# A change to a kernel

A Trainium2 kernel in raw Bass. Each change is traced through the code before it is run; then its result is given, and at the end why.

## The inputs

From the reference program:

~~~python
D_MODEL = 1024
BATCH = 1
SEQ = 256
DEPTH = 2
DEC_BATCH = 8
DEC_SEQ = 8
PAST_LEN = 2048
PAGE_SIZE = 128
PLE_DIM = 256
W_POOL = 512
POOL_WINDOWS = (2, 4, 8, 16)
N_POOL_GROUPS = 4
POOL_GROUP = W_POOL // N_POOL_GROUPS
POOL_BUF = max(POOL_WINDOWS) - 1
W_SCONV = 512
SCONV_K = 3
W_CCONV = 512
CCONV_K = 31
D_FF = 2816
N_BRANCH = 3
IN_COLS = W_POOL + 3 * W_SCONV + 2 * W_CCONV + N_BRANCH * D_MODEL
EPS = 1e-6
kernel_name = "hybrid_pool_shortconv_conformer_decoder_step"
~~~

The reference program's inputs, by name, type and shape:

~~~text
x_prompt: float32 [1, 256, 1024]
x_sample: float32 [8, 8, 1024]
p_prompt: float32 [2, 1, 256, 256]
p_sample: float32 [2, 8, 8, 256]
state_pool: float32 [2, 8, 15, 512]
state_sconv: float32 [2, 8, 2, 512]
state_cconv: float32 [2, 8, 30, 512]
g_f1_pre: float32 [2, 1024]
w_f1_gate: float32 [2, 1024, 2816]
w_f1_up: float32 [2, 1024, 2816]
w_f1_down: float32 [2, 2816, 1024]
g_f1_post: float32 [2, 1024]
g_mix_pre: float32 [2, 1024]
w_in: float32 [2, 1024, 6144]
pool_w: float32 [2, 4, 128, 128]
pool_scale: float32 [2, 512]
w_pool_out: float32 [2, 512, 1024]
sc_conv: float32 [2, 3, 512]
w_sc_out: float32 [2, 512, 1024]
cf_conv: float32 [2, 31, 512]
cf_conv_b: float32 [2, 512]
cf_ln_g: float32 [2, 512]
cf_ln_b: float32 [2, 512]
w_cf_out: float32 [2, 512, 1024]
w_o: float32 [2, 1024, 1024]
g_mix_post: float32 [2, 1024]
g_f2_pre: float32 [2, 1024]
w_f2_gate: float32 [2, 1024, 2816]
w_f2_up: float32 [2, 1024, 2816]
w_f2_down: float32 [2, 2816, 1024]
g_f2_post: float32 [2, 1024]
g_ple_pre: float32 [2, 1024]
w_ple_gate: float32 [2, 1024, 1024]
w_ple_proj: float32 [2, 256, 1024]
g_ple_post: float32 [2, 1024]
g_final: float32 [1024]
~~~

## The kernel

This version passes the check below. Parts that the changes do not touch are left out, as marked.

~~~python
from contextlib import ExitStack
import concourse.bass as bass
from concourse import mybir
F32 = mybir.dt.float32
F32R = mybir.dt.float32r
ALU = mybir.AluOpType
ACT = mybir.ActivationFunctionType
P = 128
DEPTH = 2
D = 1024
DFF = 2816
W = 512
PLE = 256
SEQ, NSEQ, SLEN = 256, 8, 8
T = SEQ + NSEQ * SLEN
TPAD = 384
DT, FT, WT, PT = D // P, DFF // P, W // P, PLE // P
EPS = 1e-6
CK, SK, WMAX = 31, 3, 16
CH, SH, AH = CK - 1, SK - 1, WMAX - 1
def padded(h):
    return h + SEQ + NSEQ * (h + SLEN)
PHASES = [("f1_up", FT // 2, DT), ("f1_dn", DT // 2, FT // 2),
          ("glu", 2, DT), ("short", 2, DT), ("pool", 1, DT), ("bgate", 1, DT),
          ("gate0", 2, DT), ("out0", 1, 2 * WT), ("gate1", 2, DT), ("out1", 1, 2 * WT),
          ("gate2", 2, DT), ("out2", 1, 2 * WT), ("wo", 2, DT),
          ("f2_up", FT // 2, DT), ("f2_dn", DT // 2, FT // 2),
          ("pg", 2, DT)]
PAIRS = {n: p for n, p, _ in PHASES}
HALF = {n: t * P for n, _, t in PHASES}
PAIR0 = {n: sum(p for _, p, _ in PHASES[:i]) for i, (n, _, _) in enumerate(PHASES)}
NPAIR = sum(PAIRS.values())
NHALF = 4 * NPAIR
HMAX = max(HALF.values())
_MOVED = [("f1_up", 4 * PAIRS["f1_up"]), ("glu", 8), ("short", 8), ("pool", 4), ("bgate", 4),
          ("gate0", 8), ("out0", 8), ("gate1", 6), ("poolw", 4), ("gate1b", 2), ("out1", 8),
          ("gate2", 8), ("out2", 8), ("f2_up", 4 * PAIRS["f2_up"]), ("pg", 8)]
MOVED0 = {n: sum(k for _, k in _MOVED[:i]) for i, (n, _) in enumerate(_MOVED)}
NMOVED = sum(k for _, k in _MOVED)
_SQ = [("post1", DT), ("pre1", DT), ("ln", WT), ("post2", DT), ("pre2", DT),
       ("post3", DT), ("pre3", DT), ("post4", DT), ("pre4", DT)]
SQ0 = {n: sum(k for _, k in _SQ[:i]) for i, (n, _) in enumerate(_SQ)}
NSQ = sum(k for _, k in _SQ)
STAT = {n: i for i, (n, _) in enumerate(_SQ)}
NSTAT = len(_SQ)
X0 = {"b1": 0, "m": DT, "b2": 2 * DT, "b3": 3 * DT, "b4": 4 * DT}
NX = 5 * DT
XH0 = {"b1": 0, "m": DT - 1, "b2": 2 * DT - 1, "b3": 3 * DT - 2, "b4": 4 * DT - 3}
NXH = 5 * DT - 4
SIG0 = {"f1": 0, "glu": FT, "gate0": FT + WT, "gate1": FT + WT + DT, "gate2": FT + WT + 2 * DT,
        "f2": FT + WT + 3 * DT, "pg": 2 * FT + WT + 3 * DT}
NSIG = 2 * FT + WT + 4 * DT
TAPS = [(k, t) for k in range(CK) for t in (0, 1)]
TAPS[12:12] = [(0, 3)]
TAPS += [(k, 2) for k in range(CK)]
TAP_AT = {u: i for i, u in enumerate(TAPS)}
NTAP = 2 * len(TAPS)
RING3 = 4
_COLS = [("g_f1_post", DT), ("g_mix_pre", DT), ("g_mix_post", DT), ("g_f2_pre", DT), ("g_f2_post", DT),
         ("g_ple_pre", DT), ("g_ple_post", DT), ("g_next", DT), ("pool_scale", WT), ("cf_conv_b", WT),
         ("cf_ln_g", WT), ("cf_ln_b", WT), ("sc_conv", SK * WT), ("cf_conv", CK * WT)]
COL = {n: sum(k for _, k in _COLS[:i]) for i, (n, _) in enumerate(_COLS)}
NCOL = sum(k for _, k in _COLS)
FIRST_G = DEPTH * NCOL
COUNTS = FIRST_G + DT
NPAR = COUNTS + WT * AH
HISTORY = [WT * NSEQ * k for k in (CH, SH, AH)]
STATES = [WT * (NSEQ + 1) * k for k in (CH, SH, AH)]
def trunk(nc, x, par, side, early, w_proj, streams, y, states):
    with ExitStack() as ctx:
        def sb(name, cols, dt=F32, where=ctx):
            return where.enter_context(nc.sbuf_tensor(name, [P, *cols], dt))
        def sem(name):
            return ctx.enter_context(nc.semaphore(name))
# ... lines 75 to 116 left out
        ps = ctx.enter_context(nc.psum_tensor("ps", [P, 8, 512], F32))
        STATB = 7
        bc = ps[:, STATB, 64:64 + T]
        FIRST_BANKS = (4, 5, 6, 3)
        PROJ = DT * PT * P
# ... lines 122 to 124 left out
        PROJ_BANKS = (4, 5, 6, 3, 2, 0, 1, 3)
        PROJ_DVE = 3
        POOLW_OUT = (ps[:, 5, 0:T], ps[:, 6, 0:T], bc, ps[:, 0, 0:T])
        LONG_SUM = (ps[:, 4, 0:T], ps[:, 5, 0:T], ps[:, 4, 0:T])
        SHORT_SUM = ps[:, 6, 0:T]
# ... lines 130 to 141 left out
        squared = sem("squared")
        f_out = sem("f_out")
        summed = sem("summed")
        stat_full = sem("stat_full")
# ... lines 146 to 196 left out
        def v_half(L, ph, pair, j):
            return L * NHALF + 4 * (PAIR0[ph] + pair) + j + 1
        def v_moved(L, ph, n):
            return L * NMOVED + MOVED0[ph] + n + 5
        def v_sq(L, name, m):
            return L * NSQ + (m + 1 if name is None else DT + SQ0[name] + m + 1)
        def v_f(L, n, m):
            return (L * 3 + n) * DT + m + 3
        def v_stat(L, name):
            return L * NSTAT + (1 if name is None else STAT[name] + 2)
        def v_x(L, b, m):
            return DT + L * NX + X0[b] + m + 1
        def v_xhi(L, b, m):
            return DT + L * NXH + XH0[b] + m + (1 if b == "m" else 0)
        def x_over_proj(L, m):
            return L * DT + min(DT, 2 * (((m + 1) * T - 1) // (2 * PT * P) + 1))
        def v_sig(L, name, m):
            return L * NSIG + SIG0[name] + m + 1
        def prompt(t):
            return t[:, 0:SEQ]
        def sample(t):
            return t[:, SEQ:T].rearrange("p (s t) -> p s t", t=SLEN)
        def pad_prompt(t, hist_rows, at):
            return t[:, at:at + SEQ]
        def pad_sample(t, hist_rows, at, n=SLEN):
            return t[:, hist_rows + SEQ:].rearrange("p (s w) -> p s w", w=hist_rows + SLEN)[:, :, at:at + n]
        def part(i, buf, hist_rows, tile, at):
            row = buf[:, tile, :]
            return pad_sample(row, hist_rows, at) if i else pad_prompt(row, hist_rows, at)
        def tok(i, row):
            return sample(row) if i else prompt(row)
        STEP = [ga[:, 0, :], ga[:, 1, :], gb[:, 0, :], gb[:, 1, :]]
        CHASE_SQ = [bg[:, i, :] for i in range(WT)] + [cc[:, i, :] for i in range(WT)]
        END_SQ = [ssq[:, :]] + CHASE_SQ[1:]
        ENDB = 2
        TAILED = ("post1", "post2", "post4")
        @block.sync
        def _(sp):
            def load_x(c):
                k = slice(c * (DT // 2), (c + 1) * (DT // 2))
                sp.dma_start(h[:, k, :], x.rearrange("p (k t) -> p k t", t=T)[:, k, :]).then_inc(x_in[c], 16)
            def load_first(halves, signal):
                n = HALF["f1_up"]
                src = streams["f1_up"][halves[0] // 2, :, :].rearrange("p (h n) -> p h n", h=2)
                at = halves[0] % 2
                sp.dma_start(raw[:, halves[0]:halves[-1] + 1, 0:n], src[:, at:at + len(halves), :]).then_inc(signal, 16)
            def load_pair(L, ph, pair):
                src = streams[ph]
                for s in range(2):
                    sp.wait_ge(w_lo, L * NHALF + 4 * (PAIR0[ph] + pair) + 2 * s + 2)
                    row = (L * PAIRS[ph] + pair) * 2 + s
                    sp.dma_start(raw[:, 2 * s:2 * s + 2, 0:HALF[ph]],
                                 src[bass.ds(row, 1), :, :].rearrange("a p (h n) -> (a p) h n", h=2)
                                 ).then_inc(raw_in[s], 16)
# ... lines 251 to 260 left out
                sp.sem_inc(tick, 1)
                sp.wait_ge(pw_split, L * 2 + 2)
                sp.dma_start(hist[:, 0:PT * T + WT * P], early[bass.ds(L, 1), :, :].rearrange("a p n -> (a p) n")).then_inc(early_in, 16)
                for ph, n, _ in PHASES:
                    if ph == "f1_dn":
                        sp.wait_ge(pw_split, L * 2 + 4)
                        sp.dma_start(hist[:, 0:sum(HISTORY)],
                                     side[bass.ds(L, 1), :, :].rearrange("a p n -> (a p) n")).then_inc(side_in, 16)
                    if ph == "f2_dn":
                        sp.wait_ge(moved, v_moved(L, "out2", DT - 1))
                        sp.dma_start(proj_raw, w_proj[bass.ds(L, 1), :, :].rearrange("a p n -> (a p) n")).then_inc(proj_in, 16)
                    if n > 2:
                        with sp.Fori(1 if ph == "f1_up" else 0, n) as i:
                            load_pair(L, ph, i)
                    else:
                        for i in range(n):
                            load_pair(L, ph, i)
                if L + 1 < DEPTH:
                    load_pair(L + 1, "f1_up", 0)
            for c in (0, 2):
                sp.wait_ge(y_ready, 2 * c + 2)
                sp.dma_start(y[:, 2 * c * T:(2 * c + 2) * T],
                             f[:, 2 * c:2 * c + 2, :].rearrange("p k t -> p (k t)")).then_inc(stored, 16)
            sp.wait_ge(stored, 16 * (DEPTH + 1 + 4))
        @block.tensor
        def _(pe):
            WARM_SIG, WARM_ROOT, WARM_X = 6, 3, 9
            def products(out, w, n, rhs_hi, rhs_lo, start, stop):
                whi, wlo = w_hi_sb[:, w, n:n + P], w_lo_sb[:, w, n:n + P]
                pe.matmul(out, whi, rhs_hi, start=start, stop=False, skip_group_check=True)
                pe.matmul(out, whi, rhs_lo, start=False, stop=False, skip_group_check=True)
                return pe.matmul(out, wlo, rhs_hi, start=False, stop=stop, skip_group_check=True)
            def wait_half(L, ph, pair, j):
                pe.wait_ge(w_lo, v_half(L, ph, pair, j) + 4)
            def pair_of_x(L, ph, pair, moved0, between={}, stat=None, banks_free=False, xl=None, inside={}):
                for j in range(4):
                    wait_half(L, ph, pair, j)
                    if j < 3 and banks_free:
                        pass
                    else:
                        pe.wait_ge(moved, moved0 + j - 4)
                    for k in range(DT):
                        if xl is not None and j == 0:
                            pe.wait_ge(x_ready, xl + k + 1)
                        if (j, k) in inside:
                            inside[j, k](L, stat)
                        mm = products(ps[:, j, 0:T], j, k * P, x_hi[:, k, :], x_lo[:, k, :], k == 0, k == DT - 1)
                    mm.then_inc(halves_done, 1)
                    if j in between:
                        between[j](L, stat)
            def first_pair(L, ph, xl, new_hi):
                def wait_hi(k):
                    n, at, b = new_hi
                    if k == 0:
                        pe.wait_ge(x0_hi, at * 4 + n + 1)
                    else:
                        pe.wait_ge(xhi_ready, v_xhi(at, b, k))
                def with_hi(j, k):
                    w = slice(k * P, (k + 1) * P)
                    out = ps[:, FIRST_BANKS[j], 0:T]
                    pe.matmul(out, w_hi_sb[:, j, w], x_hi[:, k, :], start=k == 0, stop=False, skip_group_check=True)
                    pe.matmul(out, w_lo_sb[:, j, w], x_hi[:, k, :], start=False, stop=False, skip_group_check=True)
                def with_lo(j, k):
                    return pe.matmul(ps[:, FIRST_BANKS[j], 0:T], w_hi_sb[:, j, k * P:(k + 1) * P], x_lo[:, k, :],
                                     start=False, stop=k == DT - 1, skip_group_check=True)
                for j in range(3):
                    wait_half(L, ph, 0, j)
                for k in range(DT):
                    wait_hi(k)
                    for j in range(3):
                        with_hi(j, k)
                    pe.wait_ge(x_ready, xl + k + 1)
                    for j in range(3):
                        mm = with_lo(j, k)
                        if k == DT - 1:
                            mm.then_inc(halves_done, 1)
                wait_half(L, ph, 0, 3)
                if ph == "pg":
                    pe.wait_ge(proj_act, (L + 1) * (DT - PROJ_DVE))
                for k in range(DT):
                    mm = products(ps[:, FIRST_BANKS[3], 0:T], 3, k * P, x_hi[:, k, :], x_lo[:, k, :], k == 0, k == DT - 1)
                mm.then_inc(halves_done, 1)
            def keep_warm(n, cols=T):
                for _ in range(n):
                    pe.matmul(ps[:, FIRST_BANKS[2], 0:cols], pw_hi[:, 0:P], p_hi[:, 0:cols], start=True, stop=True)
            def sums(L, name):
                n = WT if name == "ln" else DT
                tailed = name in TAILED
                pe.wait_ge(summed, v_sq(L, name, n - 1))
                for t in range(3):
                    mm = pe.matmul(ps[:, STATB, t:t + 1], ssq[:, t * P:(t + 1) * P], ones[:, 0:1], start=t == 0,
                                   stop=not tailed, skip_group_check=True)
                if tailed:
                    if name == "post4":
                        keep_warm(WARM_ROOT)
                    pe.wait_ge(squared, v_sq(L, name, n - 1))
                    for t in range(3):
                        n = min(P, T - t * P)
                        mm = pe.matmul(ps[0:n, STATB, t:t + 1], sq[:, 1, t * P:t * P + n], ones[:, 0:1], start=False,
                                       stop=True, skip_group_check=True)
                mm.then_inc(stat_full, 1)
            def spread(L, name):
                pe.wait_ge(rinv_ready, v_stat(L, name))
                for t in range(3):
                    n = min(P, T - t * P)
                    mm = pe.matmul(ps[:, STATB, 64 + t * P:64 + t * P + n], rinv[:, t:t + 1].broadcast_to([P, P]),
                                   ident[:, 0:n], start=True, stop=True)
                mm.then_inc(bc_full, 1)
            def down(L, ph, banks_left, which, n):
                with pe.Fori(0, PAIRS[ph]) as i:
                    pe.wait_ge(moved, banks_left)
                    for j in range(4):
                        g, c = j % 2, j // 2
                        wait_half(L, ph, i, j)
                        if c == 0:
                            pe.wait_ge(f_out, v_f(L, n, 2 * i + g - 2))
                        pe.wait_ge(mid_ready, L * 2 * FT + which * FT + 2 + (c + 1) * (FT // 2))
                        for k in range(FT // 2):
                            m = c * (FT // 2) + k
                            mm = products(ps[:, g, 0:T], j, k * P, mid_hi[:, m, :], mid_lo[:, m, :], m == 0, m == FT - 1)
                        mm.then_inc(halves_done, 1)
            def narrow(L, ph, kt, rhs_hi, rhs_lo):
                for j in range(4):
                    wait_half(L, ph, 0, j)
                    for c in range(2):
                        q = 2 * j + c
                        pe.wait_ge(moved, v_moved(L, ph, q) - 4)
                        for k in range(kt):
                            mm = products(ps[:, q % 4, 0:T], j, k * 2 * P + c * P, rhs_hi[:, k, :], rhs_lo[:, k, :],
                                          k == 0, k == kt - 1)
                    mm.then_inc(halves_done, 1)
            def very_first_pair():
                for j in range(4):
                    wait_half(0, "f1_up", 0, j)
                    for k in range(DT):
                        if j == 0:
                            pe.wait_ge(x_ready, k + 1)
                        if j == 3 and k == DT // 2:
                            sums(0, None)
                        mm = products(ps[:, FIRST_BANKS[j], 0:T], j, k * P, x_hi[:, k, :], x_lo[:, k, :], k == 0, k == DT - 1)
                    mm.then_inc(halves_done, 1)
            def last_sums():
                for m in range(DT):
                    if m:
                        keep_warm(1)
                    pe.wait_ge(squared, v_sq(DEPTH, None, m))
                    for t in range(3):
                        n = min(P, (T if m else TPAD) - t * P)
                        mm = pe.matmul(ps[0:n, ENDB, t:t + 1], END_SQ[m][:, t * P:t * P + n], ones[:, 0:1],
                                       start=m == 0 and t == 0, stop=m == DT - 1, skip_group_check=True)
                mm.then_inc(stat_full, 1)
            pe.wait_ge(const_ready, 6)
            for L in range(DEPTH):
# ... lines 414 to 425 left out
                keep_warm(WARM_X, T // 2)
                first_pair(L, "glu", v_x(L, "b1", -1), (0, L, "b1"))
                pair_of_x(L, "glu", 1, v_moved(L, "glu", 4), stat="pre1", banks_free=True, inside={(0, 5): sums, (1, 2): spread})
                for ph in ("short", "pool", "bgate", "gate0"):
                    for i in range(PAIRS[ph]):
# ... lines 431 to 434 left out
                def pool_products(L, _):
                    pe.wait_ge(pw_split, L * 2 + 4)
                    for g in range(WT):
                        pe.wait_ge(pm_ready, L * WT + g + 1)
                        if g == 3:
                            pe.wait_ge(moved, v_moved(L, "gate1", 4))
                        out = POOLW_OUT[g]
                        whi, wlo = pw_hi[:, g * P:(g + 1) * P], pw_lo[:, g * P:(g + 1) * P]
                        pe.matmul(out, whi, y1_hi[:, g, :], start=True, stop=False)
                        pe.matmul(out, whi, y1_lo[:, g, :], start=False, stop=False)
                        pe.matmul(out, wlo, y1_hi[:, g, :], start=False, stop=True).then_inc(poolw_done, 1)
# ... lines 446 to 456 left out
                for j in range(4):
                    wait_half(L, "wo", 1, j)
                    pe.wait_ge(f_out, v_f(L, 1, j))
                    for k in range(DT):
                        mm = products(ps[:, j, 0:T], j, k * P, x_hi[:, k, :], x_lo[:, k, :], k == 0, k == DT - 1)
# ... lines 462 to 464 left out
                spread(L, "post2")
                keep_warm(WARM_X, T // 2)
                first_pair(L, "f2_up", v_x(L, "b2", -1), (1, L, "b2"))
                pair_of_x(L, "f2_up", 1, v_moved(L, "f2_up", 4), stat="pre2", banks_free=True, inside={(0, 5): sums, (1, 2): spread})
                with pe.Fori(2, PAIRS["f2_up"]) as i:
                    pair_of_x(L, "f2_up", i, v_moved(L, "f2_up", 4 * i))
                down(L, "f2_dn", v_moved(L, "f2_up", 4 * PAIRS["f2_up"] - 3), 1, 2)
                def project(q):
                    if q == 5:
                        pe.wait_ge(f_out, v_f(L, 2, DT - 1))
                    if q == DT - 1:
                        pe.wait_ge(proj_act, L * (DT - PROJ_DVE) + 1)
                    for k in range(PT):
                        c = (2 * PT * (q // 2) + 2 * k + q % 2) * P
                        ph, pl = p_hi[:, k * T:(k + 1) * T], p_lo[:, k * T:(k + 1) * T]
                        out = ps[:, PROJ_BANKS[q], 0:T]
                        pe.matmul(out, proj_hi[:, c:c + P], ph, start=k == 0, stop=False)
                        pe.matmul(out, proj_hi[:, c:c + P], pl, start=False, stop=False)
                        mm = pe.matmul(out, proj_lo[:, c:c + P], ph, start=False, stop=k == PT - 1)
                    mm.then_inc(proj_done, 1)
                pe.wait_ge(proj_split, L + 1)
                for q in (0, 1):
                    project(q)
                sums(L, "post3")
                project(2)
                spread(L, "post3")
                for q in range(3, DT):
                    project(q)
                pe.wait_ge(proj_dve, L * PROJ_DVE + PROJ_DVE)
                first_pair(L, "pg", v_x(L, "b3", -1), (2, L, "b3"))
                pair_of_x(L, "pg", 1, v_moved(L, "pg", 4), stat="pre3", banks_free=True, inside={(0, 1): sums, (0, 5): spread})
                keep_warm(WARM_SIG)
                sums(L, "post4")
                keep_warm(WARM_ROOT)
                spread(L, "post4")
                keep_warm(WARM_X, T // 2)
            last_sums()
            spread(DEPTH, None)
        @block.scalar
        def _(act):
            def split(L, ph, pair, j):
                if j % 2 == 0:
                    act.wait_ge(raw_in[j // 2], (L * NPAIR + PAIR0[ph] + pair + 1) * 16)
                act.wait_ge(halves_done, v_half(L, ph, pair, j))
                n = HALF[ph]
                act.activation(w_hi_sb[:, j, 0:n], raw[:, j, 0:n], ACT.Copy).then_inc(w_hi, 1)
            def square(src, L, name, m, par):
                act.wait_ge(summed, v_sq(L, name, m - 2))
                act.activation(sq[:, par, :], src, ACT.Square).then_inc(squared, 1)
            def finish_root(L, name):
                act.wait_ge(stat_full, v_stat(L, name))
                twice = 4.0 if name in ("post1", "post3") else 1.0
                width = W if name == "ln" else D
                e = eps[:, 1:2] if twice == 4.0 else eps[:, 0:1]
                act.activation(root[:, :], ps[:, ENDB if L == DEPTH else STATB, 0:3], ACT.Sqrt, bias=e, scale=twice / width).then_inc(root_ready, 1)
            def keep_rb(L, name):
                act.wait_ge(bc_full, v_stat(L, name))
                act.activation(rb[:, :], bc, ACT.Copy).then_inc(rb_ready, 1)
            def output(src, L, name, m, par, gain):
                square(src, L, name, m, par)
                act.activation(f[:, bass.ds(m, 1), :] if not isinstance(m, int) else f[:, m, :], src, ACT.Copy,
                               scale=cur[:, bass.ds(COL[gain] + m, 1)] if not isinstance(m, int)
                               else cur[:, COL[gain] + m:COL[gain] + m + 1]).then_inc(f_out, 1)
            def last_output(src, L, name, m, par, gain, nxt):
                square(src, L, name, m, par)
                act.activation(f[:, m, :], src, ACT.Copy, scale=cur[:, COL[gain] + m:COL[gain] + m + 1]).then_inc(f_out, 1)
                finish_root(L, name)
                split(*nxt, 3)
            def keep_product(L, q):
                act.wait_ge(proj_done, L * DT + q + 1)
                act.activation(gate[:, q, :], ps[:, PROJ_BANKS[q], 0:T], ACT.Copy).then_inc(proj_act, 1)
            def chase(L, n, pre, gain):
                if n == 2:
                    keep_product(L, 3)
                    keep_product(L, 4)
                for m in range(1, DT + 1):
                    if m < DT:
                        act.wait_ge(h_ready, L * 4 * DT + n * DT + m + 1)
                        if n == 2:
                            act.wait_ge(proj_done, x_over_proj(L, m))
                        act.activation(x_hi[:, m, :], h[:, m, :], ACT.Copy,
                                       scale=cur[:, COL[gain] + m:COL[gain] + m + 1]).then_inc(xhi_ready, 1)
                    else:
                        act.wait_ge(h_ready, L * 4 * DT + n * DT + m)
                    act.activation(CHASE_SQ[m - 1], h[:, m - 1, :], ACT.Square).then_inc(squared, 1)
                    if n == 2 and m + 4 < DT:
                        keep_product(L, m + 4)
            def keep_norm(L, pre, ph):
                for j in range(3):
                    split(L, ph, 1, j)
                finish_root(L, pre)
                act.preload_act_table(ACT.Sigmoid)
                keep_rb(L, pre)
                split(L, ph, 1, 3)
            def sigmoid(out, src, L, ph, n):
                act.wait_ge(moved, v_moved(L, ph, n))
                act.activation(out, src, ACT.Sigmoid).then_inc(sig, 1)
            def up_step(L, ph, nxt, pair, prev_pair, split_from=0):
                for j in range(4):
                    if j >= split_from:
                        split(L, nxt, pair, j)
                    if j % 2 == 1:
                        sigmoid(sg[:, j // 2, :], ga[:, j // 2, :], L, ph, 4 * prev_pair + j - 1)
            def down_step(L, ph, nxt, pair, prev_pair, name, gain, last=False):
                for j in range(4):
                    if j >= 2:
                        act.wait_ge(halves_done, v_half(L, ph, prev_pair, j) + 4)
                        if j == 3 and last:
                            last_output(ps[:, 1, 0:T], L, name, DT - 1, 1, gain, (L, nxt, pair))
                            break
                        output(ps[:, j % 2, 0:T], L, name, 2 * prev_pair + j % 2, j % 2, gain)
                    split(L, nxt, pair, j)
            def ffn(L, up, dn, after, name, gain):
                up_step(L, up, up, 1, 0, split_from=4)
                if up == "f1_up":
                    act.wait_ge(early_in, L * 16 + 16)
                    act.activation(p_hi[:, :], p_raw, ACT.Copy).then_inc(pw_hi_ready, 1)
                    act.activation(pw_hi[:, :], pw_raw, ACT.Copy).then_inc(pw_hi_ready, 1)
                with act.Fori(2, PAIRS[up]) as i:
                    up_step(L, up, up, i, i - 1)
                up_step(L, up, dn, 0, PAIRS[up] - 1)
                if up == "f2_up":
                    act.wait_ge(proj_in, L * 16 + 16)
                    act.wait_ge(halves_done, v_half(L, up, PAIRS[up] - 1, 3) + 4)
                    act.activation(proj_hi, proj_raw, ACT.Copy).then_inc(proj_hi_ready, 1)
                act.preload_act_table(ACT.Sqrt)
                with act.Fori(1, PAIRS[dn]) as i:
                    down_step(L, dn, dn, i, i - 1, name, gain)
                down_step(L, dn, after, 0, PAIRS[dn] - 1, name, gain, last=True)
            tap_of_3 = iter(range(1, CK))
            def product3(L):
                k = next(tap_of_3, None)
                if k is None:
                    return
                if k == 1:
                    act.wait_ge(hist_in, L * 6 + 2)
# ... lines 601 to 607 left out
            def gates(L, ph, group, name, m0, nxt, pair):
                for j in range(4):
                    split(L, nxt, pair, j)
                    sigmoid(gate[:, m0 + j, :], ga[:, j % 2, :], L, group, j)
                    product3(L)
# ... lines 613 to 634 left out
            for L in range(DEPTH):
# ... lines 636 to 638 left out
                act.wait_ge(par_ready, L + 1)
                ffn(L, "f1_up", "f1_dn", "glu", "post1", "g_f1_post")
                chase(L, 0, "pre1", "g_mix_pre")
                keep_norm(L, "pre1", "glu")
                for pair in range(2):
                    nxt = [("glu", 1), ("short", 0)][pair]
                    for j in range(4):
                        if pair:
                            split(L, nxt[0], nxt[1], j)
                        if j % 2 == 1:
                            act.wait_ge(moved, v_moved(L, "glu", 4 * pair + j))
                            act.activation(sg[:, j // 2, :], gb[:, j // 2, :], ACT.Sigmoid).then_inc(sig, 1)
                for nxt in (("short", 1), ("pool", 0), ("bgate", 0), ("gate0", 0)):
# ... lines 652 to 676 left out
                for j in range(4):
# ... lines 678 to 683 left out
                    if j == 2:
                        act.preload_act_table(ACT.Sqrt)
                        finish_root(L, "ln")
                        act.preload_act_table(ACT.Sigmoid)
                for t in range(WT):
# ... lines 689 to 706 left out
                split(L, "wo", 0, 3)
                for pair, nxt in ((0, ("wo", 1)), (1, ("f2_up", 0))):
                    for j in range(4):
                        act.wait_ge(halves_done, v_half(L, "wo", pair, j) + 4)
                        if pair == 1 and j == 3:
                            last_output(ps[:, 3, 0:T], L, "post2", DT - 1, 1, "g_mix_post", (L, "f2_up", 0))
                            break
                        output(ps[:, j, 0:T], L, "post2", 4 * pair + j, j % 2, "g_mix_post")
                        split(L, *nxt, j)
                chase(L, 1, "pre2", "g_f2_pre")
                keep_norm(L, "pre2", "f2_up")
                act.wait_ge(staged, L * 6 + 6)
                act.dma_start(states[bass.ds(L, 1), :, :].rearrange("a p n -> (a p) n"), hist[:, :]).then_inc(stored, 16)
                ffn(L, "f2_up", "f2_dn", "pg", "post3", "g_f2_post")
                chase(L, 2, "pre3", "g_ple_pre")
                keep_norm(L, "pre3", "pg")
# ... lines 723 to 730 left out
                act.preload_act_table(ACT.Sqrt)
                finish_root(L, "post4")
                if nxt_layer:
                    split(*nxt_layer, 3)
                if nxt_layer:
                    chase(L, 3, "pre4", "g_next")
            for m in range(DT):
                act.wait_ge(h_ready, DEPTH * 4 * DT - DT + m + 1)
                act.activation(END_SQ[m][:, 0:T], h[:, m, :], ACT.Square).then_inc(squared, 1)
            finish_root(DEPTH, None)
            for c in (1, 3):
                act.wait_ge(y_ready, 2 * c + 2)
                act.dma_start(y[:, 2 * c * T:(2 * c + 2) * T],
                              f[:, 2 * c:2 * c + 2, :].rearrange("p k t -> p (k t)")).then_inc(stored, 16)
            act.wait_ge(stored, 16 * (DEPTH + 1 + 4))
        @block.vector
        def _(dve):
            def split(L, ph, pair, j):
                dve.wait_ge(w_hi, v_half(L, ph, pair, j))
                n = HALF[ph]
                dve.tensor_tensor(w_lo_sb[:, j, 0:n], raw[:, j, 0:n], w_hi_sb[:, j, 0:n].bitcast(F32),
                                  ALU.subtract).then_inc(w_lo, 1)
            def add_square(L, name, m, par, src=None):
                dve.wait_ge(squared, v_sq(L, name, m))
                first = isinstance(m, int) and m == 0
                src = sq[:, par, :] if src is None else src
                ends = name in TAILED and isinstance(m, int) and m == DT - 2
                if first:
                    dve.tensor_copy(ssq[:, 0:T], src).then_inc(summed, 1)
                else:
                    dve.wait_ge(summed, v_sq(L, name, m - 1))
                    dve.tensor_tensor(ssq[:, 0:T], ssq[:, 0:T], src, ALU.add).then_inc(summed, 2 if ends else 1)
            def invert(L, name):
                dve.wait_ge(root_ready, v_stat(L, name))
                dve.reciprocal(rinv[:, :], root[:, :]).then_inc(rinv_ready, 1)
            def keep_product(L, q):
                dve.wait_ge(proj_done, L * DT + q + 1)
                dve.tensor_copy(gate[:, q, :], ps[:, PROJ_BANKS[q], 0:T]).then_inc(proj_dve, 1)
            def ple_h(i):
                c = COL["g_ple_post"] + i
                dve.scalar_tensor_tensor(h[:, i, :], STEP[i % len(STEP)], cur[:, c:c + 1], h[:, i, :], ALU.mult, ALU.add).then_inc(h_ready, 1)
            def boundary(L, n, b, post, pre, gain, nxt):
                g = COL[gain]
                before = L * 4 * DT + n * DT
                def step(i):
                    if i >= len(STEP):
                        dve.wait_ge(h_ready, before + i - len(STEP) + 1)
                    if i == DT - 1 and n < 3:
                        dve.wait_ge(f_out, v_f(L, n, i))
                    dve.tensor_tensor(STEP[i % len(STEP)], (f if n < 3 else gate)[:, i, :], bc, ALU.mult).then_inc(step_t, 1)
                def new_h(i):
                    dve.wait_ge(step_t, before + i + 1)
                    if n < 3:
                        dve.tensor_tensor(h[:, i, :], h[:, i, :], STEP[i % len(STEP)], ALU.add).then_inc(h_ready, 1)
                    else:
                        ple_h(i)
                def x_low(m):
                    if m == 0:
                        dve.wait_ge(x0_hi, L * 4 + n + 1)
                    else:
                        dve.wait_ge(xhi_ready, v_xhi(L, b, m))
                    dve.scalar_tensor_tensor(x_lo[:, m, :], h[:, m, :], cur[:, g + m:g + m + 1],
                                             x_hi[:, m, :].bitcast(F32), ALU.mult, ALU.subtract).then_inc(x_ready, 1)
                if n == 2:
                    keep_product(L, 0)
                    keep_product(L, 1)
                if n == 3:
                    split(*nxt, 1)
                invert(L, post)
                if n == 2:
                    keep_product(L, 2)
                if n == 3:
                    split(*nxt, 2)
                dve.wait_ge(bc_full, v_stat(L, post))
                if n < 3:
                    dve.wait_ge(f_out, v_f(L, n, DT - 2))
                step(0)
                new_h(0)
                dve.wait_ge(h_ready, before + 1)
                if n == 2:
                    dve.wait_ge(proj_done, x_over_proj(L, 0))
                dve.tensor_scalar(x_hi[:, 0, :], h[:, 0, :], cur[:, g:g + 1], None, ALU.mult).then_inc(x0_hi, 1)
                step(1)
                x_low(0)
                new_h(1)
                for i in range(2, DT):
                    step(i)
                    new_h(i)
                    x_low(i - 1)
                x_low(DT - 1)
                split(*nxt, 3)
                for m in range(DT):
                    if m == DT // 2:
                        split(nxt[0], nxt[1], 1, 0)
                    add_square(L, pre, m, None, CHASE_SQ[m])
            def keep_norm(L, n, pre, ph):
                split(L, ph, 1, 1)
                invert(L, pre)
                split(L, ph, 1, 2)
                dve.wait_ge(rb_ready, L * 4 + n + 1)
            def move(out, bank):
                dve.tensor_tensor(out, ps[:, bank, 0:T], rb[:, :], ALU.mult).then_inc(moved, 1)
            def up_step(L, ph, which, nxt, pair, prev_pair, banks, split_from=0):
                for j in range(4):
                    g = j // 2
                    dve.wait_ge(halves_done, v_half(L, ph, prev_pair, j) + 4)
                    if j % 2 == 0:
                        dve.wait_ge(mid_ready, L * 2 * FT + which * FT + 2 * prev_pair + g + 1)
                    move((ga, gb)[j % 2][:, g, :], banks[j])
                    if j >= split_from:
                        split(L, nxt, pair, j)
            def down_step(L, nxt, pair, prev_pair, name, last=False):
                for j in range(4):
                    if j == 2 or j == 3 and not (last and name in TAILED):
                        add_square(L, name, 2 * prev_pair + j % 2, j % 2)
                    if j < 3 or not last:
                        split(L, nxt, pair, j)
            def ffn(L, up, dn, after, which, name):
                up_step(L, up, which, up, 1, 0, FIRST_BANKS, split_from=3)
                if up == "f1_up":
                    dve.wait_ge(pw_hi_ready, L * 2 + 2)
                    dve.tensor_tensor(p_lo[:, :], p_raw, p_hi[:, :].bitcast(F32), ALU.subtract).then_inc(pw_split, 1)
                    dve.tensor_tensor(pw_lo[:, :], pw_raw, pw_hi[:, :].bitcast(F32), ALU.subtract).then_inc(pw_split, 1)
                with dve.Fori(2, PAIRS[up]) as i:
                    up_step(L, up, which, up, i, i - 1, range(4))
                up_step(L, up, which, dn, 0, PAIRS[up] - 1, range(4))
                if up == "f2_up":
                    dve.wait_ge(proj_hi_ready, L + 1)
                    dve.tensor_tensor(proj_lo, proj_raw, proj_hi.bitcast(F32), ALU.subtract).then_inc(proj_split, 1)
                down_step(L, dn, 1, 0, name)
                with dve.Fori(2, PAIRS[dn]) as i:
                    down_step(L, dn, i, i - 1, name)
                down_step(L, after, 0, PAIRS[dn] - 1, name, last=True)
            def gate_step(L, ph, group, pair, nxt, sname, m0, banks=range(4), taps=(), short=False):
                for j in range(4):
                    dve.wait_ge(halves_done, v_half(L, ph, pair, j) + 4)
                    dve.wait_ge(sig, v_sig(L, sname, m0 + j - 2))
                    move(ga[:, j % 2, :], banks[j])
                    split(L, *nxt, j)
                    if short:
                        short_gate(L, j)
                    if j < len(taps):
                        long_taps(L, taps[j])
            todo = iter(TAPS)
            def long_taps(L, n):
                for _ in range(n):
                    k, t = next(todo)
                    c = COL["cf_conv"] + k * WT + t
                    if k == 0:
                        dve.wait_ge(glu_ready, L * WT + t + 1)
                    row = cc[:, t, :]
                    for i in range(2):
                        src = part(i, cbuf, CH, t, k)
                        before = tok(i, row if t == 3 else LONG_SUM[t])
                        dst = tok(i, row) if k == CK - 1 else before
                        if k == 0:
# ... lines 887 to 908 left out
            def short_gate(L, t):
                dve.wait_ge(c3, L * NC3 + 2 * SK * (t + 1))
                dve.wait_ge(moved, v_moved(L, "bgate", t))
                dve.tensor_tensor(f[:, t, :], f[:, t, :], bg[:, t, :], ALU.mult).then_inc(c3, 1)
# ... lines 913 to 929 left out
            for L in range(DEPTH):
# ... lines 931 to 937 left out
                keep_norm(L, 0, None, "f1_up")
                ffn(L, "f1_up", "f1_dn", "glu", 0, "post1")
                boundary(L, 0, "b1", "post1", "pre1", "g_mix_pre", (L, "glu", 0))
                keep_norm(L, 1, "pre1", "glu")
                for n, (ph, pair, nxt) in enumerate([("glu", 0, ("glu", 1)), ("glu", 1, ("short", 0)),
                                                     ("short", 0, ("short", 1)), ("short", 1, ("pool", 0))]):
                    for j in range(4):
# ... lines 945 to 1004 left out
                def x_of_sum(m):
                    dve.wait_ge(xhi_ready, v_xhi(L, "m", m))
                    dve.tensor_tensor(x_lo[:, m, :], f[:, m, :], x_hi[:, m, :].bitcast(F32), ALU.subtract).then_inc(x_ready, 1)
# ... lines 1008 to 1040 left out
                add_branch(2, ("wo", 0), True)
                for pair, nxt in ((0, ("wo", 1)), (1, ("f2_up", 0))):
                    for j in range(4):
                        if pair == 0 or j < 3:
                            add_square(L, "post2", 4 * pair + j, j % 2)
                            split(L, *nxt, j)
                boundary(L, 1, "b2", "post2", "pre2", "g_f2_pre", (L, "f2_up", 0))
                keep_norm(L, 2, "pre2", "f2_up")
                ffn(L, "f2_up", "f2_dn", "pg", 1, "post3")
                boundary(L, 2, "b3", "post3", "pre3", "g_ple_pre", (L, "pg", 0))
                keep_norm(L, 3, "pre3", "pg")
                def embed(m):
                    dve.wait_ge(sig, v_sig(L, "pg", m))
                    dve.tensor_tensor(gate[:, m, :], gate[:, m, :], sg[:, m % RING3, :], ALU.mult).then_inc(ple_out, 1)
# ... lines 1055 to 1093 left out
        def _(pool):
            def wait_alone(s, value):
                pool.wait_ge(s, value)
                pool.sem_inc(tick, 1)
# ... lines 1098 to 1111 left out
            NPS = sum(g + 1 + 3 + 1 + 1 for g in range(WT))
            steps = [sum(k + 1 + 5 for k in range(g)) for g in range(WT)]
            tap_of_3 = iter(range(1, CK))
            def add3(L, n=1):
                for _ in range(n):
                    k = next(tap_of_3)
                    pool.wait_ge(prod3, L * (CK - 1) + k)
                    if k == 1:
                        pool.wait_ge(tap, L * NTAP + 2 * TAP_AT[0, 3] + 2)
                    else:
                        pool.wait_ge(tap3, L * (CK - 1) + k - 1)
                    pool.tensor_tensor(cc[:, 3, :], cc[:, 3, :], sg[:, k % RING3, :], ALU.add).then_inc(tap3, 1)
            def pooling(L, g):
                n = L * NPS + steps[g]
                w, wide = 2 << g, padded(AH)
                src, s = abuf[:, g, :], 0
                pool.wait_ge(moved, v_moved(L, "pool", g))
                for k in range(g + 1):
                    a, d = 2 * (1 << k) - 1, 1 << k
                    dst = win[:, k % 2, :]
                    pool.tensor_tensor(dst[:, a:wide], src[:, a:wide], src[:, a - d:wide - d], ALU.add).then_inc(pstep, 1)
                    s += 1
                    if k:
# ... lines 1135 to 1140 left out
                wait_alone(pstep, n + s)
                pool.tensor_scalar(src[:, AH:wide], src[:, AH:wide], 1.0 / w, None, ALU.mult).then_inc(pstep, 1)
                s += 1
                pool.wait_ge(pstep, n + s)
# ... lines 1145 to 1158 left out
            pool.memset(gb[:, 1, :], 0.0).then_inc(stored, 16)
            pool.memset(sg[:, 1, :], 0.0).then_inc(f_out, 2)
            pool.memset(sg[:, 0, :], 0.0).then_inc(pw_split, 2)
            pool.wait_ge(const_ready, 4)
# ... lines 1163 to 1166 left out
            for L in range(DEPTH):
# ... lines 1168 to 1180 left out
                for t in range(WT):
                    pool.wait_ge(sig, v_sig(L, "glu", t))
                    for view in (0, 1):
                        dst = pad_sample(cbuf[:, t, :], CH, CH) if view else pad_prompt(cbuf[:, t, :], CH, CH)
# ... lines 1185 to 1219 left out
                def add_branch(b):
                    for m in range(DT):
                        pool.wait_ge(moved, v_moved(L, f"out{b}", m))
                        if b == 2:
                            pool.wait_ge(added, L * 2 * DT + m + 1)
                        pool.tensor_tensor(f[:, m, :], f[:, m, :], gb[:, m % 2, :], ALU.add).then_inc(added, 1)
# ... lines 1226 to 1239 left out
                add_branch(2)
                with pool.Fori(0, PAIRS["f2_up"]) as i:
                    hidden(L, "f2_up", 1, i)
def _tiles(w, rows, cols):
    w = w.reshape(*w.shape[:-2], rows, P, cols, P)
    return w.swapaxes(-3, -2)
def _slots(halves):
    import numpy as np
    d, n, t = halves.shape[:3]
    a = halves.reshape(d, n // 2, 2, t, P, P).transpose(0, 1, 4, 2, 3, 5)
    return np.ascontiguousarray(a.reshape(d * (n // 2), P, 2 * t * P))
def _layout(i):
    import numpy as np
# ... lines 1253 to 1264 left out
    gate = lambda n: z[:, 6 * WT + n * DT:6 * WT + (n + 1) * DT]
    st["glu"], st["short"] = _slots(pairs(blk(4), blk(5))), _slots(pairs(blk(1), blk(3)))
    st["pool"], st["bgate"] = _slots(blk(0)), _slots(blk(2))
    for n, (b, w) in enumerate(((1, "w_sc_out"), (0, "w_pool_out"), (2, "w_cf_out"))):
# ... lines 1269 to 1276 left out
    def cols(a):
        return a.reshape(-1, P).T
    nxt = np.concatenate([i["g_f1_pre"][1:], i["g_final"][None]])
    blocks = []
# ... lines 1281 to 1290 left out
    def feature_major(prompt, sample, k):
        a = np.concatenate([prompt.reshape(SEQ, -1), sample.reshape(NSEQ * SLEN, -1)])
        return a.T.reshape(k, P, T).transpose(1, 0, 2).reshape(P, k * T)
    x = feature_major(i["x_prompt"], i["x_sample"], DT)
    p = np.stack([feature_major(i["p_prompt"][l], i["p_sample"][l], PT) for l in range(DEPTH)])
# ... lines 1296 to 1302 left out
    arrays = dict(x=x, par=par, side=side, early=np.concatenate([p, pw], 2), proj=proj, **{f"w_{k}": v for k, v in st.items()})
    return {f"in_{k}": np.ascontiguousarray(v) for k, v in arrays.items()}
def kernel(**inputs):
    import numpy as np
# ... lines 1307 to 1310 left out
    a = {n: nc.dram_tensor(n, v.shape, F32, kind="ExternalInput").ap() for n, v in arrays.items()}
    y = nc.dram_tensor("out_y", (P, DT * T), F32, kind="ExternalOutput").ap()
    states = nc.dram_tensor("out_states", (DEPTH, P, sum(STATES)), F32, kind="ExternalOutput").ap()
# ... lines 1314 to 1326 left out
    got += [new[n, i] for i in range(2) for n in "asc"]
    return tuple(np.ascontiguousarray(g) for g in got)
~~~

## The check

Each version is built for the chip and then run in the instruction-level simulator with its race detector on. The run must end, and the outputs must be finite and agree with the reference within bounds. A version can fail by a data race, a semaphore race, a deadlock, NaN or inf, wrong values, a read of memory that it has not written, or a refusal by the build. The simulator fills memory that was never written with NaN and refuses most reads of bytes that still belong to an earlier tile.

## Change 1, to the kernel above

~~~diff
--- before.py
+++ after.py
@@ -323,17 +323,20 @@
                 def with_lo(j, k):
                     return pe.matmul(ps[:, FIRST_BANKS[j], 0:T], w_hi_sb[:, j, k * P:(k + 1) * P], x_lo[:, k, :],
                                      start=False, stop=k == DT - 1, skip_group_check=True)
-                for j in range(3):
+                wide = 4 if ph in ("glu", "f2_up") else 3
+                for j in range(wide):
                     wait_half(L, ph, 0, j)
                 for k in range(DT):
                     wait_hi(k)
-                    for j in range(3):
+                    for j in range(wide):
                         with_hi(j, k)
                     pe.wait_ge(x_ready, xl + k + 1)
-                    for j in range(3):
+                    for j in range(wide):
                         mm = with_lo(j, k)
                         if k == DT - 1:
                             mm.then_inc(halves_done, 1)
+                if wide == 4:
+                    return
                 wait_half(L, ph, 0, 3)
                 if ph == "pg":
                     pe.wait_ge(proj_act, (L + 1) * (DT - PROJ_DVE))
@@ -527,9 +530,13 @@
                                else cur[:, COL[gain] + m:COL[gain] + m + 1]).then_inc(f_out, 1)
             def last_output(src, L, name, m, par, gain, nxt):
                 square(src, L, name, m, par)
+                if name in TAILED:
+                    split(*nxt, 3)
+                    finish_root(L, name)
                 act.activation(f[:, m, :], src, ACT.Copy, scale=cur[:, COL[gain] + m:COL[gain] + m + 1]).then_inc(f_out, 1)
-                finish_root(L, name)
-                split(*nxt, 3)
+                if name not in TAILED:
+                    finish_root(L, name)
+                    split(*nxt, 3)
             def keep_product(L, q):
                 act.wait_ge(proj_done, L * DT + q + 1)
                 act.activation(gate[:, q, :], ps[:, PROJ_BANKS[q], 0:T], ACT.Copy).then_inc(proj_act, 1)
@@ -801,6 +808,8 @@
                     keep_product(L, 2)
                 if n == 3:
                     split(*nxt, 2)
+                elif n < 2:
+                    split(*nxt, 3)
                 dve.wait_ge(bc_full, v_stat(L, post))
                 if n < 3:
                     dve.wait_ge(f_out, v_f(L, n, DT - 2))
@@ -818,7 +827,8 @@
                     new_h(i)
                     x_low(i - 1)
                 x_low(DT - 1)
-                split(*nxt, 3)
+                if n >= 2:
+                    split(*nxt, 3)
                 for m in range(DT):
                     if m == DT // 2:
                         split(nxt[0], nxt[1], 1, 0)
~~~

### Trace

1. The diff, hunk by hunk.
   - `first_pair`: for `glu` and `f2_up`, all four halves run inside the k loop, in banks 4, 5, 6 and 3. The function then returns, so the late `wait_half(L, ph, 0, 3)` moves before the loop. `pg` keeps width 3.
   - `last_output`: for names in `TAILED` (here post1 and post2), `split(*nxt, 3)` and `finish_root` come before the Copy from PSUM into `f[:, 7, :]`. post3 keeps its order.
   - `boundary`: for n = 0 and 1, the vector `split(*nxt, 3)` moves from after `x_low(DT - 1)` to between `invert` and the `bc_full` wait.
   - End of `boundary`: the old split remains for n = 2 and 3.

2. Do the half counters still line up? The use of `v_half(...)+4` for `halves_done` and `w_lo` fits a starting value of 4. For glu pair 0, the scalar split j = 3 waits for `halves_done` to show that the preceding pair's half 3 is finished. PE finished that half before scalar could take its square. `w_hi` is still incremented in the order 0, 1, 2, 3, and so is `w_lo`, because j = 0..2 are split in `down_step` or the wo loop and j = 3 in `boundary`. In the changed loop, four `then_inc(halves_done, 1)` fire at k = 7, one per j in order. The total of four per pair is unchanged.

3. Does the earlier `wait_half(..., 3)` deadlock? PE has already issued `sums` and `spread(L, "post2")`. `spread` needs `rinv_ready`, which comes from `invert`, which needs `root_ready`. Scalar does square, split 3, `finish_root`. `finish_root` needs `stat_full`, and `sums` needs `summed` and `squared` only. None of these needs the vector split 3. Vector then does invert and split 3, whose `w_hi` is already posted. PE passes the half wait, then waits for `x0_hi`, which vector posts after `bc_full` from `spread`. No cycle appears.

4. Does vector stall on `f_out`? `v_f(L, n, 6)` is met by the outputs before the last one. `step(7)` waits for `v_f(L, n, 7)`, posted by the Copy, which scalar reaches without needing anything from vector beyond `stat_full` and its inputs. `xhi_ready` for m = 1 comes later in `chase`, still after the Copy. This closes.

5. Are raw and weight slots safe? Raw slot 3 is reloaded only once `w_lo` reaches the value for halves 2 and 3, and that increment is on the vector split itself. `w_lo_sb[:, 3]` is overwritten only after `w_hi`, which follows `halves_done` for its previous use. ACT.Copy is the function used for splits throughout, and copy is in every table set, so placing it before the Sqrt loads no wrong table.

6. Numerics in the four-wide loop: each j has its own bank, start is at k = 0 on the first product, and stop is on `with_lo` at k = 7. The same three product terms are summed, reordered only for j = 3. Each start flag clears only its own 2 KiB bank, so no group loses its bits.

7. Bank 3 for glu: who used it before? The last `f1_up` pair wrote banks 0..3, and vector moved bank 3 before splitting half 3 of `f1_dn` pair 0. PE waited for that half in `down`. `down` itself writes only `ps[:, g, 0:T]` with g = 0 or 1. The delayed Copy in post1 reads `ps[:, 1, 0:T]`, while glu pair 0 writes 4, 5, 6 and 3. Bank 1 is written again in pair 1, whose half 1 needs the scalar split in `keep_norm`, issued after the Copy and after `chase`. glu is clean.

8. Bank 3 for `f2_up`: the wo phase differs. PE writes `products(ps[:, j, 0:T], ...)` with j up to 3, so the output m = 7 lies in bank 3. Scalar reads it by `last_output(ps[:, 3, 0:T], L, "post2", DT - 1, ...)`: once for the Square, once for the Copy into `f[:, 7, :]`. The new four-wide loop issues `with_hi(3, 0)` into `FIRST_BANKS[3]`, also bank 3, with start=True. What orders the Copy before that write?

9. Listing PE's waits up to `with_hi(3, 0)`:
   - `squared`/`summed` in `sums`: cover the Square only.
   - `rinv_ready` in `spread`: descends from `root_ready`, incremented by the Sqrt. The Copy now comes after that Sqrt.
   - `wait_half(L, "f2_up", 0, 3)`: vector split 3, fed by the scalar split 3, also before the Copy now.
   - `x0_hi` at value L*4+2: vector `step(0)`, `new_h(0)`, `tensor_scalar`. The vector wait there is `f_out >= v_f(L, 1, 6)`. For L = 0 that is 8+6+3 = 17; the pool memset gives 2, so 17 means fifteen outputs, i.e. up to m = 6 of wo. The Copy for m = 7 brings 18.
   
   None reaches the Copy. The first wait that does is `xhi_ready` at k = 1, after `with_hi(3, 0)` is issued. `x_ready` for k = 0 comes from `x_low(0)`, which waits for `x0_hi` only.

10. Was this closed earlier by the removed ordering? Before, half 3 was computed after `wait_half(..., 3)`, whose vector split came after `x_low(7)` and so after `step(7)` with its wait for `v_f(L, 1, 7)`. In addition, the Copy preceded `finish_root`. The diff removes both protections together. Lines 462 to 464 of the PE side are left out; they stand before `spread`, and no printed line suggests a wait for output 7 there.

11. Is it visible in practice? The Copy of 320 columns probably ends before the vector split of 1024 columns and the steps finish, so values may well be right on the simulated schedule. The Trainium skill states that engines run in parallel and are ordered only by semaphores, and that a PE write against a scalar read of one bank × quadrant is a collision. Timing supplies no semaphore edge, so the race detector has an unordered read and write pair.

12. Remaining places: `pg` uses width 3, its `proj_act` wait stays, and n = 2 and 3 in `boundary` keep their split in place. `first_pair` for `pg` is unchanged.

13. Weighing: counters, slots, glu and deadlock checks close. The one open item is bank 3 in wo to `f2_up`: the scalar Copy for output 7 against PE's `with_hi(3, 0)`, present in layer 0 on every schedule as an unordered pair. The forecast is a data race.

Verdict before the run: it fails with a data race (chance of passing: 7 in 100).

### Result

The version failed with a data race.

~~~text
PsumBankConflict: PSUM bank conflict (core 0): PE WRITE(ps) and the earlier Activation READ(ps) both use PSUM bank 3, partitions 0-31, and nothing orders them: the earlier instruction is Activation instruction #338 and engine PE is only synchronized with Activation instructions through #337.
Prior Instruction I-7679 : ACT Activation out=[dt.float32@f_set+2240:[[2560, 128], [1, 320]]] in=[dt.float32@ps_set+1536:[[4096, 128], [1, 320]], 0, dt.float32@cur_set+23:[[216, 128], [1, 1]], 0] func=ActivationFunctionType.Copy  update:S[f_out]++1
Current Instruction I-2902 :  PE Matmult out=[dt.float32@ps_set+1536:[[4096, 128], [1, 320]]] in=[dt.float32r@x_hi_set:[[2560, 128], [1, 320]], dt.float32r@w_hi_sb_set+4224:[[5632, 128], [1, 128]]] start_tensor_calc=True stop_tensor_calc=False tile_size=(128, 128) tile_position=(0, 0) 
~~~

## Trying a fix

Steps 8 and 9 found it: the Activation READ #338 (I-7679) is the delayed Copy of output 7, and the PE WRITE (I-2902) is `with_hi(3, 0)`, both on bank 3. PE is synchronized only through #337, so it needs a wait on that Copy's `f_out`.

~~~diff
--- before.py
+++ after.py
@@ -330,4 +330,6 @@
                     wait_hi(k)
                     for j in range(wide):
+                        if ph == "f2_up" and j == 3 and k == 0:
+                            pe.wait_ge(f_out, v_f(L, 1, DT - 1))
                         with_hi(j, k)
                     pe.wait_ge(x_ready, xl + k + 1)
~~~

For L = 0 the wait is for 18: 2 from the memset, 8 outputs of `f1_dn`, 8 of `wo`; layer 1 adds 24. The last increment belongs to the Copy itself. That Copy needs only `stat_full`, which PE has already posted, so no deadlock arises. `glu` keeps its order through bank 1's later split. A second fault hidden behind the first, or in a left-out line, remains the main risk, and it looks small. Chance of passing: 90 in 100.

The patched version passed the check.

The run confirms that the wait closes the reported conflict and that nothing else fails in the check; the patched version was not run on a chip. It cures the fault, giving up only the overlap of the Copy with `with_hi(3, 0)` and later PE work. Putting the post2 Copy back before `finish_root` would also mend it, at the cost of that reordering. "needs only `stat_full`" is false: `square` waits for `summed` and the split for `halves_done`, which come before PE's wait too. That the new wait is met follows from printed lines: `spread` before it waits for `rinv_ready`, which descends from the post2 Sqrt and so from `stat_full`, and the Copy is scalar's next instruction after that Sqrt, with no wait between.

## Why change 1 failed

The rule is in the message and on the Trainium skill's PSUM page: two engines that share a bank and quadrant need a semaphore between them. Before the change, the Copy preceded the Sqrt, so `spread` covered it; half 3 also came after the k loop with its `xhi_ready` waits. On a chip, nothing in the failing version prevents an overlap, which that page says raises a collision error and corrupts the read; whether the timing would overlap is not run.

The trace in hindsight. The forecast was right. Steps 8 and 9 decided it, and they hold. Step 10 leaves out one old protection: the bank 3 products stood after the k loop with its `xhi_ready` waits. Step 2 infers the starting value 4 of `halves_done` and `w_lo`; the lines that would set it are not printed. Step 4 names `stat_full` among what scalar needs from vector, but PE posts it; vector's part is the `summed` that `sums` waits for. Steps 3 and 10 rest on the left-out PE lines before `spread`; the message settles that no wait for output 7 hides there. Step 11's durations are a guess, not run. The patched version keeps the four-wide loop and both moved splits, and its pass bears out the deadlock and glu checks.

To carry over. When a read of PSUM is moved behind the increment that other engines chain from, and a later phase's write to that bank is moved earlier, list every wait ahead of the new first write and check that one descends from the read itself or from a later compute instruction or explicit drain of the reading engine, bank by bank for each phase using the shared helper.
